# A change to a kernel

A Trainium2 kernel in Tile. Each change is traced through the code before it is run; then its result is given, and at the end why.

## The inputs

From the reference program:

~~~python
D_MODEL = 1024
BATCH = 1
SEQ = 256
DEPTH = 2
GRID_W = 64
CTX_LEN = 256
N_MIXERS = 3
D_FF = 4 * D_MODEL
DEEPNORM_ALPHA = (2 * DEPTH) ** 0.25
DEEPNORM_BETA = (8 * DEPTH) ** -0.25
LN_EPS = 1e-5
RMS_EPS = 1e-6
GLA_HEADS = 4
GLA_DK = D_MODEL // 2
GLA_DV = D_MODEL
GLA_HK = GLA_DK // GLA_HEADS
GLA_HV = GLA_DV // GLA_HEADS
GLA_RANK = 16
GLA_GATE_NORM = 16.0
GLA_CHUNK = 64
GLA_IN = 2 * GLA_DK + 2 * GLA_DV + 2 * GLA_RANK
SSD_DI = 2 * D_MODEL
SSD_HEADDIM = 64
SSD_HEADS = SSD_DI // SSD_HEADDIM
SSD_GROUPS = 8
SSD_REP = SSD_HEADS // SSD_GROUPS
SSD_STATE = 128
SSD_CONV = 5
SSD_CHUNK = 64
SSD_GN = SSD_GROUPS * SSD_STATE
SSD_CONV_DIM = SSD_DI + 2 * SSD_GN
SSD_IN = SSD_DI + SSD_CONV_DIM + 2 * SSD_HEADS
HY_ORDER = 2
HY_SHORT = 3
HY_EMB = 33
HY_FW = 64
HY_DECAY_TARGET = 1e-2
HY_FAST_DECAY = 0.3
HY_SLOW_DECAY = 1.5
HY_FILTER_GAIN = 0.05
HEAD_DIM = 64
ROPE_BASE = 10000.0
EPS = 1e-6
NEG_INF = -1e30
Q_BLOCK = 128
NA_HEADS = 8
NA_WIN_R = 8
NA_WIN_C = 16
def setup_inputs(seed=0):
    out = dict(first_inputs(seed))
    for name, value in second_inputs(seed + 1).items():
        if name != "x":
            out[name + "_2"] = value
    return out
def setup_inputs(seed=0):
    import zlib
    import numpy as np
    out = dict(_drawn_inputs(seed))
    spreads = {}
    factors = {'gla_b_a2': 5.122,
     'gla_norm': 8.0,
     'ssd_conv_b': 8.0,
     'ssd_d': 8.0,
     'ssd_norm': 8.0,
     'na_rpb_2': 8.0,
     'na_q_g_2': 8.0,
     'na_k_g_2': 8.0,
     'mla_cq_g_2': 8.0,
     'mla_ckv_g_2': 6.794,
     'mla_q_g_2': 8.0,
     'mla_k_g_2': 8.0,
     'diff_q_g_2': 8.0,
     'diff_k_g_2': 8.0,
     'diff_lk1_2': 5.045,
     'diff_lq2_2': 8.0,
     'diff_lk2_2': 3.063,
     'diff_subln_g_2': 3.768}
    for name, (base, spread) in spreads.items():
        noise = np.random.default_rng([zlib.crc32(name.encode()), seed]).standard_normal(out[name].shape)
        drawn = base * np.exp(spread * noise) if base else spread * noise
        out[name] = __import__('jax').numpy.asarray(drawn.astype(out[name].dtype))
    for name, factor in factors.items():
        out[name] = (out[name] * factor).astype(out[name].dtype)
    return out
~~~

## The kernel

This version passes the check below. Parts that the changes do not touch are left out, as marked.

~~~python
import math
from collections import deque
from contextlib import ExitStack, contextmanager
import numpy as np
import concourse.bass as bass
import concourse.tile as tile
from concourse import mybir
from concourse.masks import make_identity
F32 = mybir.dt.float32
F32R = mybir.dt.float32r
I32 = mybir.dt.int32
U8 = mybir.dt.uint8
AF = mybir.ActivationFunctionType
ALU = mybir.AluOpType
AX = mybir.AxisListType
# ... lines 16 to 28 stand in the diff
EPRIO = 500
FSTOP = 7
SBEG = 0
SLO = "gpsimd"
MPOOL = (1,)
NRT = 3
RTE = "sg"
GPRIO = 300
GF = 150
GFIN = 26
GPK = (1,)
# ... lines 40 to 48 left out
ORP, ORT = 0, (0, 1, 2, 3)
OWP = (100, 0)
FWP = (0, 0)
RPRIO = 1000
NRW = 1
ACCB, PSB = ("acc", 4), ("ps", 3)
GTS = "nak-naq-k0-k1-dk"
GTB = {n: ACCB for n in ("nak", "naq", "ckv", "cq", "q0", "k0", "q1", "k1", "dq", "dk")}
Q1, Q2, Q3, Q4 = "gpsimd", "gpsimd", "gpsimd", "gpsimd"
LOMIX = ("vector", "gpsimd")
B2LO = ("vector", "vector")
# ... lines 60 to 66 stand in the diff
SHQ, XB2 = 1, 18
XDA, XKA, XSA, RTA, YP = 0, 0, 0, 2, 1
GRATE = (0, 0.6, 0.6, 0.6)
GAINENG = "gpsimd"
CPRIO = 4000
D = 1024
KD = D // P
ALPHA = (2 * 2) ** 0.25
GLA_LEVELS = (64, 32, 16, 8, 4, 2, 1)
def _ku(kb, wd):
    return max(u for u in range(1, kb + 1) if kb % u == 0 and u * wd <= 1024)
def _tile_w(w, chunks, ku=None):
# ... lines 79 to 82 left out
    for wd in chunks:
        ku = ku0 or _ku(kb, wd)
        blk = w[:, c0:c0 + wd].reshape(kb // ku, ku, P, wd).transpose(0, 2, 1, 3)
        out.append(np.ascontiguousarray(blk).reshape(-1))
# ... lines 87 to 91 left out
def _snake_idx(n):
    idx = np.arange(n)
    g = idx.reshape(-1, 64).copy()
# ... lines 95 to 97 left out
def _gla_masks():
# ... lines 99 to 101 left out
    for c in GLA_LEVELS:
        B = (p // (2 * c)) * 2 * c + c
        f.append(np.where(p >= B, (t >= B) & (t <= p), (t > p) & (t <= B - 1)))
        b.append(np.where(p < B, (t >= p) & (t <= B - 1), (t >= B) & (t < p)))
    f.append(t <= p)
    b.append(t >= p)
# ... lines 108 to 112 left out
    for li, c in enumerate(GLA_LEVELS[2:]):
        same = (j // (2 * c)) == (i // (2 * c))
# ... lines 115 to 122 left out
OFF2 = {n: (1024 * sum(w for _, w in IN2[:i]), IN2[i][1]) for i, (n, _) in enumerate(IN2)}
# ... lines 124 to 132 left out
def host_block2(A, I):
# ... lines 134 to 144 left out
    for l in range(2):
# ... lines 146 to 148 left out
        A[f"win2{l}"] = _tile_w(I["w_in_2"][l], [w for _, w in IN2])
# ... lines 150 to 232 left out
class K:
    def __init__(self, tc, A, out, ctx, dbg=None):
# ... lines 235 to 240 left out
        self.bgtag = ("aps", 1)
# ... lines 242 to 244 left out
        self.cst = ctx.enter_context(tc.tile_pool(name="cst", bufs=1))
        self.per = ctx.enter_context(tc.tile_pool(name="per", bufs=1))
        self.sb = None
        self.dr = ctx.enter_context(tc.tile_pool(name="dr", bufs=1, space=bass.MemoryType.DRAM))
        self.hs = [self.dr.tile([P, D], F32, name=f"hs{t}") for t in range(2)]
        self.psp = ctx.enter_context(tc.tile_pool(name="psp", bufs=1, space=PSUM))
        self.ident = self.cst.tile([P, P], F32, name="ident")
        make_identity(nc, self.ident)
        self.ones = self.cst.tile([P, P], F32, name="ones")
        nc.vector.memset(self.ones, 1.0)
        self.mhalf = self.cst.tile([P, 4], F32, name="mhalf")
        nc.vector.memset(self.mhalf, -0.5)
        self.sel = self.cst.tile([P, 8], F32, name="sel")
        nc.vector.memset(self.sel, 0.0)
        for g in range(4):
            nc.vector.tensor_copy(out=self.sel[32 * g:32 * g + 32, :], in_=self.ident[32 * g:32 * g + 32, 32 * g:32 * g + 8])
    @contextmanager
    def phase(self, name):
        old = self.sb
        with self.tc.tile_pool(name=name, bufs=1, reuse_waits="tile") as pool:
            self.sb = pool
            yield
        self.sb = old
    @contextmanager
    def prio(self, d):
        self.tc.cur_priority += d
        yield
        self.tc.cur_priority -= d
    def t(self, shape, tag, bufs=2, dt=F32):
        self.n += 1
        return self.sb.tile(list(shape), dt, name=f"{tag}_{self.n}", tag=tag, bufs=bufs)
    def tp(self, shape, tag, bufs=2, dt=F32):
        self.n += 1
        return self.per.tile(list(shape), dt, name=f"{tag}_{self.n}", tag=tag, bufs=bufs)
    def tx(self, shape, tag, dt):
        self.n += 1
        return self.xp.tile(list(shape), dt, name=f"{tag}_{self.n}", tag=tag, bufs=self.xbufs)
    def ta(self, shape, tag, bufs=2):
        self.n += 1
        return self.adap.tile(list(shape), F32, name=f"{tag}_{self.n}", tag=tag, bufs=bufs)
    def ps(self, tag="ps", bufs=3, shape=(P, 512)):
        self.n += 1
        return self.psp.tile(list(shape), F32, name=f"{tag}_{self.n}", tag=tag, bufs=bufs)
# ... lines 288 to 290 left out
    def rsqrt(self, v, n, tag="rsq"):
# ... lines 292 to 302 left out
        for _ in range(3):
# ... lines 304 to 307 left out
    def rows(self, ap1, n, tag, bufs=1):
# ... lines 309 to 311 left out
    def unit(self, w, off, ku, wd, mode):
        with self.prio(-self.wprio):
            return self._unit(w, off, ku, wd, mode)
    def _unit(self, w, off, ku, wd, mode):
        nc = self.nc
        n = ku * wd
        raw = self.tp([P, 1024], "wr", 3)
        nc.sync.dma_start(out=raw[:, :n], in_=w[off:off + P * n].rearrange("(p f) -> p f", p=P))
# ... lines 320 to 323 left out
        nc.scalar.copy(out=hi[:, :n], in_=raw[:, :n])
        eng = self.loeng
        if eng == "mix":
            self.nlo = getattr(self, "nlo", 0) + 1
            eng = LOMIX[self.nlo % len(LOMIX)]
        getattr(nc, eng).tensor_tensor(out=lo[:, :n], in0=raw[:, :n], in1=hi[:, :n].bitcast(F32), op=ALU.subtract)
        return [(hi[:, i * wd:(i + 1) * wd], lo[:, i * wd:(i + 1) * wd]) for i in range(ku)]
    def gemm(self, w, off, kb, wd, x, jobs):
# ... lines 332 to 335 left out
        for kind, c0, nco, t0, nt, sink in jobs:
            nf = nt if kind == "F" else nco
            if free < nf:
                banks.append(dict(ps=self.ps("acc", 4), first=True, left=0))
                free = 512
            b = banks[-1]
            place.append((b, 512 - free, nf))
            b["left"] += 1
            free -= nf
        for g in range(kb // ku):
            parts = self.unit(w, off, ku, wd, x.mode)
            off += P * ku * wd
            for (kind, c0, nco, t0, nt, sink), (b, fo, nf) in zip(jobs, place):
                M = nco if kind == "F" else nt
                o = b["ps"][:M, fo:fo + nf]
                for i in range(ku):
# ... lines 352 to 361 left out
                    for ti, (wp, xp) in enumerate(terms):
# ... lines 363 to 367 left out
                        mm = nc.tensor.matmul(out=o, lhsT=wv if kind == "F" else xv, rhs=xv if kind == "F" else wv,
                                              start=b["first"], stop=fin and b["left"] == 0)
                        b["first"] = False
            self.anchor = mm.ins.name
            if self.rate:
                self.tick()
        for (kind, c0, nco, t0, nt, sink), (b, fo, nf) in zip(jobs, place):
            M = nco if kind == "F" else nt
            sink(b["ps"][:M, fo:fo + nf])
        return off
    def grow_x(self, x, nk, n):
        for _ in range(nk):
            x.h.append(self.tx([P, n], "xh", F32R if x.mode == "r3" else F32))
            if x.mode == "r3":
                x.l.append(self.tx([P, n], "xl", F32R))
# ... lines 383 to 385 left out
    def put_x(self, x, k, ps, affine=None, t0=0):
        nc = self.nc
        n = x.h[k].shape[1]
        if affine is None:
            h = x.h[k][:, t0:t0 + ps.shape[1]]
            nc.scalar.copy(out=h, in_=ps)
# ... lines 392 to 394 left out
        if x.mode == "r3" and all(bi == 0.0 for *_, bi in affine):
            for c0, c1, sc, _ in affine:
# ... lines 397 to 404 left out
        if x.mode == "r3":
            nc.scalar.copy(out=x.h[k], in_=f)
            nc.vector.tensor_tensor(out=x.l[k], in0=f, in1=x.h[k].bitcast(F32), op=ALU.subtract)
    def transposed(self, x, src, affine_of=None, k0=0):
        nc = self.nc
        nt = len(src)
        for i in range(src[0].shape[1] // P):
            p = self.ps()
            for t in range(nt):
                nc.tensor.transpose(p[:, t * P:(t + 1) * P], src[t][:, i * P:(i + 1) * P], self.ident)
            self.put_x(x, k0 + i, p[:, :nt * P], None if affine_of is None else affine_of(k0 + i))
    def silu_cols(self, cc, tag):
        nc = self.nc
        s = self.adap.tile([P, KD, 38], F32, name=tag)
        nc.vector.memset(s, 0.0)
        x = self.tp([P, KD, 2], "scx")
        th = self.tp([P, KD, 2], "sct")
        nc.sync.dma_start(out=x, in_=cc)
        nc.scalar.activation(out=th, in_=x, func=AF.Tanh, scale=0.5)
        nc.vector.scalar_tensor_tensor(out=th, in0=th, scalar=1.0, in1=x, op0=ALU.add, op1=ALU.mult)
        nc.vector.tensor_scalar(out=s[:, :, 6:8], in0=th, scalar1=0.5, scalar2=None, op0=ALU.mult)
        return s
# ... lines 427 to 494 stand in the diff
                mybir.DependencyClass.NoSync, mybir.DependencyReason.SCHED_ONLY), reason="not ahead of its unit")
    def ada(self, w, m, s, bt, sets, tag, plus=0.0, early=False, group=None):
        res = {si: self.cst.tile([P, KD], F32, name=f"{tag}_{m}_{si}") for si in sets}
        for half in range(2):
            dst = [(si, res[si][:, half * 4:half * 4 + 4]) for si in sets]
            self.bg.append(self.ada_chunk(w, 2 * m + half, s, bt, dst, plus, early, group or self.group(1)))
        return res
    def group(self, n):
        return dict(n=n, p=None, dst=[])
    def tick(self):
        self.owed = min(self.owed + self.rate, 8)
# ... lines 506 to 517 left out
    def row_load(self, d, tag="row", bufs=4, eng="sync"):
        r = self.t([P, D], tag, bufs)
        getattr(self.nc, eng).dma_start(out=r, in_=d.rearrange("k p -> (k p)").partition_broadcast(P))
        return r
    def col_to_dram(self, col, bank=("ps", 3)):
# ... lines 523 to 528 left out
        nc.scalar.copy(out=t, in_=p[:KD, :P])
        nc.sync.dma_start(out=d, in_=t)
        return d
    def row_halves(self, col):
# ... lines 533 to 535 left out
        for c in range(2):
            res.append(self.t([P, 512], "btg", NBTG))
            nc.sync.dma_start(out=res[c], in_=d[4 * c:4 * c + 4, :].rearrange("k p -> (k p)").partition_broadcast(P))
        return res
    def stats(self, r, t, half):
        if t not in self.st:
            self.st[t] = self.tp([P, 2, 6], "lnst", 4)
        self.nc.vector.bn_stats(out=self.st[t][:, half, :], in_=r[t][:, half * 512:(half + 1) * 512])
    def norm(self, r, ts, out=None):
# ... lines 545 to 547 left out
        for i, t in enumerate(ts):
# ... lines 549 to 554 left out
        for i, t in enumerate(ts):
            o = r[t] if out is None else out[i]
# ... lines 557 to 567 left out
    def fill_x(self, x, r, c0, cols):
        nc = self.nc
        sc, bi = cols
        for k in range(KD):
# ... lines 572 to 581 left out
            if x.mode == "r3":
                nc.scalar.copy(out=h, in_=f)
                nc.vector.tensor_tensor(out=x.l[k][:, c0:c0 + 256], in0=f, in1=h.bitcast(F32), op=ALU.subtract)
    def gain(self, r, i, eng=None, after=False):
        eng = eng or getattr(self.nc, GAINENG)
        g, b = self.rows(self.A["lng"][i, :], D, "row", 4), self.rows(self.A["lnb"][i, :], D, "row", 4)
        for x in r:
            o = eng.tensor_tensor(out=x, in0=x, in1=g, op=ALU.mult)
            if after:
                self.not_before(o)
            eng.tensor_tensor(out=x, in0=x, in1=b, op=ALU.add)
    def mod_cols(self, sh, sc1, i):
        nc = self.nc
        if i is None:
# ... lines 596 to 603 left out
    def ffn(self, l, h, u, gates, mode, between=None, later=None):
# ... lines 605 to 607 left out
        acc = [self.t([P, D], "facc", nt) for _ in range(nt)]
        off1 = off2 = 0
        self.rate = FRATE[l]
        self.wprio = FWP[l]
        for q in range(4):
# ... lines 613 to 615 left out
            for c in range(2):
                def sink(p, k, c0, hx=hx):
# ... lines 618 to 623 left out
                    else:
                        f = self.t([P, 512], "fsq", 2)
                        nc.scalar.activation(out=f[:, :n], in_=r[:, :n], func=AF.Square)
                        nc.scalar.copy(out=hx.h[k][:, cs], in_=f[:, :n])
# ... lines 628 to 637 left out
                if later is not None and q == c == 0:
                    later()
            for c in range(2):
                if nt == 4 and 2 * q + c >= FSTOP:
                    self.rate = 0
                def sink2(p, t):
                    cs = slice(c * 512, (c + 1) * 512)
                    a = acc[t][:, cs]
                    if q == 0:
                        nc.scalar.copy(out=a, in_=p)
                    elif q < 3:
                        nc.vector.tensor_tensor(out=a, in0=p, in1=a, op=ALU.add)
                    else:
# ... lines 651 to 653 left out
                        self.stats(acc, t, c)
# ... lines 655 to 659 left out
                if q == 3 and c == 1 and between is not None:
                    self.gemm(A[f"w2{l}"], off2, 8, 512, hx, jobs[:2])
                    between(acc)
# ... lines 663 to 666 left out
        return acc
    def gla(self, u, mode):
        nc, A = self.nc, self.A
        msk = []
        for d, nm in enumerate(("gm_f", "gm_b")):
# ... lines 672 to 675 left out
            msk.append(mr)
# ... lines 677 to 679 left out
        nc.vector.tensor_copy(out=onesr, in_=self.ones[:, :2])
# ... lines 681 to 692 left out
        def sink_a(p):
            for d in range(2):
                nc.scalar.copy(out=aT[32 * d:32 * d + 16, :], in_=p[32 * d:32 * d + 16, :])
        self.gemm(A["gwa"], 0, KD, 64, u, [("F", 0, 64, 0, 512, sink_a)])
        og = X(mode)
        off = 0
        def project(h):
            nonlocal off
# ... lines 701 to 705 left out
            def sink_vg(p, t):
                nc.scalar.copy(out=v[:, t, :], in_=p[:, 0:256])
# ... lines 708 to 711 left out
            jobs = [("F", 0, P, 0, 512, lambda p: nc.scalar.mul(out=qT, in_=p, mul=128 ** -0.5)),
                    ("F", P, P, 0, 512, lambda p: nc.scalar.copy(out=kT, in_=p))]
            off = self.gemm(A["gwin"], off, KD, 256, u, jobs)
            jobs = [("T", 0, 512, t * P, P, (lambda p, t=t: sink_vg(p, t))) for t in range(4)]
            off = self.gemm(A["gwin"], off, KD, 512, u, jobs)
            self.rate = 0
            return qT, kT, v, sg
        def decay(h):
            hs = slice(h * P, (h + 1) * P)
            hi, lo = [], []
            for d in range(2):
                if h % 2:
                    hi.append(self.tx([P, 512], "xh", F32R))
                    lo.append(self.tx([P, 512], "xl", F32R))
                else:
                    hi.append(self.t([P, 512], "glah", 2, F32R))
                    lo.append(self.t([P, 512], "glal", 2, F32R))
# ... lines 729 to 734 left out
            e = [self.tp([P, 512], "xtmp", 2) for _ in range(2)]
# ... lines 736 to 741 left out
            for d in range(2):
                nc.vector.scalar_tensor_tensor(out=e[d], in0=logits(d), scalar=0.0, in1=e[d], op0=ALU.min, op1=ALU.subtract)
                nc.scalar.copy(out=hi[d], in_=e[d])
                nc.vector.tensor_tensor(out=lo[d], in0=e[d], in1=hi[d].bitcast(F32), op=ALU.subtract)
            return [[(hi[d][:, t * P:(t + 1) * P], lo[d][:, t * P:(t + 1) * P]) for t in range(4)] for d in range(2)]
        def states(la, kT, v):
# ... lines 748 to 750 left out
            for n, (d, t) in enumerate(((0, 0), (0, 1), (0, 2), (1, 1), (1, 0), (1, 3))):
                for i, x in enumerate(la[d][t]):
# ... lines 753 to 763 left out
            for n, (d, t) in enumerate(nst):
                for i, x in enumerate(la[d][t]):
# ... lines 766 to 770 left out
            for d, order in ((0, (0, 1, 2)), (1, (1, 0, 3))):
                nxt = {0: 1, 1: 2, 2: 3} if d == 0 else {1: 0, 0: 3, 3: 2}
                prev = None
                for t in order:
# ... lines 775 to 779 left out
                    if prev is None:
                        nc.scalar.copy(out=s, in_=pkv[:, :256])
# ... lines 782 to 788 left out
        def factors(t, d, la, S, qT, kT):
# ... lines 790 to 792 left out
            for half in range(2):
                p = self.ps()
                for i, x in enumerate(la[d][t]):
                    nc.tensor.matmul(out=p, lhsT=x, rhs=msk[d][:, half * 512:(half + 1) * 512],
                                     start=i == 0, stop=i == 1)
                nc.scalar.activation(out=E[:, half * 512:(half + 1) * 512], in_=p, func=AF.Exp, scale=1.0 / 16)
# ... lines 799 to 802 left out
            for li, c in ((0, 64), (1, 32)):
                xv = E[:, li * P:(li + 1) * P].rearrange("p (n h c) -> p n h c", h=2, c=c)
                for hf in range(2):
                    src = qs if hf == 1 - d else ks
                    (nc.gpsimd if d in GPX else nc.vector).tensor_tensor(out=xv[:, :, hf, :], in0=xv[:, :, hf, :],
                                            in1=src.rearrange("p (n h c) -> p n h c", h=2, c=c)[:, :, hf, :],
                                            op=ALU.mult)
            return E, KE, QE
        def products(t, f, qT, kT):
            tt = slice(t * P, (t + 1) * P)
            pa = self.ps("aps", 1)
            for i in range(2):
                nc.tensor.matmul(out=pa[:, 0:P], lhsT=kT[:, tt], rhs=qT[:, tt], start=i == 0, stop=i == 1)
            for d, (E, KE, QE) in enumerate(f):
# ... lines 817 to 829 left out
        def attend(t, f, qT, kT, S, v, osb, ss):
# ... lines 831 to 833 left out
            nc.scalar.copy(out=AT, in_=pa[:, 0:P])
# ... lines 835 to 841 left out
            todo = [(qdec[d], S[d][t]) for d in range(2) if S[d][t] is not None] + [(AT, v[:, t, :])]
            for i, (a, b) in enumerate(todo):
                nc.tensor.matmul(out=po[:, :256], lhsT=a, rhs=b, start=i == 0, stop=i == len(todo) - 1)
            nc.scalar.copy(out=osb[:, t, :], in_=po[:, :256])
# ... lines 846 to 865 left out
        for h in range(4):
            ss = self.t([P, 4], "gss", 2)
            osb = self.t([P, 4, 256], "go", 1)
            for t in range(4):
# ... lines 870 to 873 left out
                for d in range(2):
# ... lines 875 to 877 left out
                    if t < 3:
                        with self.prio(-GPRIO + GF):
                            f.append(factors(t + 1, d, la, S, qT, kT))
                    elif h < 3:
                        with self.prio(-GPRIO + GF):
                            f.append(factors(0, d, la2, S2, *nxt[:2]))
# ... lines 884 to 897 left out
    def ssd_dt(self, u):
# ... lines 899 to 902 left out
        xb, r = (self.t([P, 4, P], "sM", 3)[:, :, :64] for _ in range(2))
        off = P * KD * 64
        raw = self.tp([P, 1024], "wr", 3)
        nc.sync.dma_start(out=raw[:, :512], in_=A["swin"][0:off].rearrange("(p f) -> p f", p=P))
        w = [self.t([P, 4, P], "srt", NRT, F32R).rearrange("p r c -> p (r c)") for _ in range(2)]
        nc.scalar.copy(out=w[0], in_=raw[:, :512])
        nc.vector.tensor_tensor(out=w[1], in0=raw[:, :512], in1=w[0].bitcast(F32), op=ALU.subtract)
        sb = self.t([P, 4, P], "sM", 3).rearrange("p r c -> p (r c)")
        for c0 in (0, 256):
            p = self.ps("acc", 4)
            for k in range(KD):
                for i, (a, b) in enumerate(((0, u.h), (0, u.l), (1, u.h))):
                    nc.tensor.matmul(out=p[:64, :256], lhsT=w[a][:, k * 64:(k + 1) * 64], rhs=b[k][:, c0:c0 + 256],
                                     start=k == i == 0, stop=k + 1 == KD and i == 2)
            nc.scalar.copy(out=sb[:64, c0:c0 + 256], in_=p[:64, :256])
# ... lines 918 to 922 left out
        e, q = (self.t([P, 4, P], "sL", 2)[:, :, :64] for _ in range(2))
# ... lines 924 to 940 left out
        one = self.ones
# ... lines 942 to 945 left out
        for n, (terms, d) in enumerate(zip(plan, dirs)):
            for i, (m, t) in enumerate(terms):
# ... lines 948 to 952 left out
        for n, t in enumerate((0, 1, 2, 0, 1, 3)):
# ... lines 954 to 956 left out
    def ssd(self, u, mode):
# ... lines 958 to 964 left out
        off = P * KD * 64
# ... lines 966 to 968 left out
        raw = self.grow_x(X(mode), 8, 512)
        for x in (0, 1):
            lst, dst = (raw.h, yx.h) if x == 0 else (raw.l, yx.l)
            for tl in lst:
                dst += [tl[:, 0:256], tl[:, 256:512]]
# ... lines 974 to 981 left out
        for g in range(8):
            hs = slice(g * 4, g * 4 + 4)
            xc = []
            def conv(p, j, s0, g=g, xc=xc):
# ... lines 986 to 997 left out
                if j == len(xc):
                    xc.append(self.t([P, 2, 256], "sxc", 8))
# ... lines 1000 to 1002 left out
            if g == 0:
                jobs = [("F", j * P, P, 0, 256, (lambda p, j=j: conv(p, j, 0))) for j in range(3)]
                with self.lo_on(LOENG):
                    self.gemm(A["swin"], off, KD, 512, u, jobs)
# ... lines 1007 to 1016 left out
            off = self.gemm(A["swin"], off, KD, 512, u, jobs + [last])
# ... lines 1018 to 1023 left out
            with self.lo_on(SLO, True):
                off = self.gemm(A["swin"], off, KD, 256, u, jobs)
            xw = {}
            btok, xd = [], []
            for t in range(4):
# ... lines 1029 to 1032 left out
                nc.scalar.copy(out=b, in_=p[:, 256:384])
                btok.append(b)
                px = p[:, 0:256].rearrange("p (r c) -> p r c", c=64)
                for n, tt in enumerate((0, 1, 2, 0, 1, 3)):
# ... lines 1037 to 1040 left out
                if t >= 2:
                    x = self.t([P, 4, 64], "sxd", 4)
                    nc.scalar.copy(out=x, in_=px)
                    w = self.t([P, 4, 64], "sxk", 2)
                    by_head(w, px, dsk[:, hs], XKA)
                    xd.append((x, w))
# ... lines 1047 to 1053 left out
            nc.scalar.copy(out=s0, in_=pst.rearrange("p (d c) -> p d c", d=2))
# ... lines 1055 to 1066 left out
            for t in range(2):
# ... lines 1068 to 1074 left out
                for d in range(2):
                    for i, x in enumerate((dah.bitcast(F32), dal)):
# ... lines 1077 to 1132 left out
    def out_resid(self, w, kb, x, h, gates, fac=None, between=None):
        nc = self.nc
        nt = len(h)
        res = [self.t([P, D], "yacc", nt) for _ in range(nt)]
        off = 0
        self.wprio = OWP[nt == 2]
        todo = []
        pool = fac is None and ORP
# ... lines 1141 to 1143 left out
        for c in range(2):
            cs = slice(c * 512, (c + 1) * 512)
            def sink(p, t, c=c, cs=cs):
                if fac is None:
                    if c == 0:
                        nc.scalar.copy(out=res[t][:, cs], in_=p)
# ... lines 1150 to 1165 left out
            if ORS and between is not None:
                todo.append((off, jobs))
                off += kb * P * 512
                continue
            if c == 1 and between is not None:
                self.gemm(w, off, kb, 512, x, jobs[:2])
                between(res)
                jobs = jobs[2:]
            off = self.gemm(w, off, kb, 512, x, jobs)
# ... lines 1175 to 1182 left out
    def block1(self, mode="r3", upto=99):
# ... lines 1184 to 1192 left out
        bt = [self.cst.tile([P, 48], F32, name=f"adabc{l}") for l in range(2)]
        for l in range(2):
            nc.scalar.dma_start(out=bt[l], in_=A[f"adabc{l}"])
        def load_x(tag, eng="sync"):
            xt = []
            for t in range(4):
                x = self.t([P, D], tag, 4)
                src = A["ctx"] if t < 2 else A["x"]
                getattr(nc, eng).dma_start(out=x, in_=src[(t % 2) * P:(t % 2 + 1) * P, :])
                xt.append(x)
            return xt
        ada = [A["ada0"], A["ada1"]]
        u = self.new_x(mode, KD, 512)
        with self.phase("start"):
            grp = self.group(4)
            scl = self.ada(ada[0], 1, s, bt[0], (0, 1), "am0", 1.0, True, grp)
            shf = self.ada(ada[0], 0, s, bt[0], (0, 1), "am0", 0.0, True, grp)
            self.finish(0)
            xt = load_x("H")
            for n in range(2):
                self.fill_x(u, xt[2 * n:2 * n + 2], n * 256, (scl[1 - n], shf[1 - n]))
        am = {}
        for m in range(2, 6):
# ... lines 1216 to 1221 stand in the diff
            self.bgtag = ("acc", 4)
            og = self.gla(u, mode)
            self.finish(GFIN)
            with self.prio(-RPRIO):
                rows = [self.col_to_dram(am[0, 2][i], ("acc", 4)) for i in range(2)]
            self.rate, self.bgtag = 0, ("aps", 1)
        with self.phase("ffn0"):
            gl, gc = (self.row_load(d, eng=RLQ) for d in rows)
            xt = load_x("H", RLQ)
            sh, sc = am[0, 3], am[0, 4]
            cols = [self.mod_cols(sh[i], sc[i], 0) for i in (1, 0)]
# ... lines 1233 to 1250 left out
            r = self.ffn(0, r, u, gates0, mode, between0, lambda r=r: self.gain(r, 0, after=True))
            u = u1
            self.norm_pair(u, r, 1, self.cols1[1])
            self.finish(12)
            for t in range(2):
                getattr(nc, Q4).dma_start(out=self.hs[t], in_=r[2 + t])
        if upto < 2:
            return
        with self.phase("ssd"):
            yx, fac = self.ssd(u, mode)
            self.rate = 0
# ... lines 1262 to 1274 stand in the diff
                    h[t].append(x)
            gl = self.row_of(am[1, 2][0])
            u = self.new_x(mode, KD, 512)
            self.ctx_to_x(u)
            r = self.out_resid(A["swout"], 16, yx, h, [gl, gl], fac)
            with self.prio(EPRIO):
                self.nak_ctx(u)
            self.close_xp()
            with self.tc.tile_pool(name="xpf", bufs=1, reuse_waits="tile") as self.xp:
                sh, sc = am[1, 3], am[1, 4]
                u = self.new_x(mode, KD, 256)
# ... lines 1286 to 1293 left out
            y = [self.ty() for _ in range(4)]
# ... lines 1295 to 1298 left out
            for t in range(2):
                self.dump(f"h4_{t}", y[2 + t])
                getattr(nc, Q3).dma_start(out=self.x2[0][2 + t], in_=y[2 + t])
            self.b_norm_to_x(u, y[2:], 256, sc[0])
        self.first2 = y, u
    def ctx_norm(self):
        nc = self.nc
        self.yt = [self.dr.tile([P, 256], F32, name=f"yt{k}") for k in range(KD)]
        y = [self.t([P, D], "yctx", 2) for _ in range(2)]
# ... lines 1308 to 1310 left out
        for k in range(KD):
# ... lines 1312 to 1315 left out
            nc.scalar.copy(out=f, in_=p[:, :256])
            nc.sync.dma_start(out=self.yt[k], in_=f)
    def ctx_to_x(self, u):
        nc = self.nc
        sc, bi = self.b_mod(0)[1]
        for k in range(KD):
# ... lines 1322 to 1329 left out
            nc.scalar.copy(out=h, in_=f)
            nc.vector.tensor_tensor(out=u.l[k][:, :256], in0=f, in1=h.bitcast(F32), op=ALU.subtract)
    def nak_ctx(self, u):
        nc = self.nc
        self.nak0 = [self.dr.tile([P, 512], F32, name=f"nak0_{t}") for t in range(2)]
        def sink(p, t):
            x = self.t([P, 512], "frelu", 2)
            nc.scalar.copy(out=x, in_=p)
            getattr(nc, Q4).dma_start(out=self.nak0[t], in_=x)
# ... lines 1339 to 1349 left out
        return self.yp.tile([P, D], F32, name=f"by_{self.n}", tag="by", bufs=4)
    def b_mod(self, l):
        am = self.am2[l]
        res = []
        for si in range(2):
            c = self.tp([P, KD], "bsc", 4)
            self.nc.vector.tensor_tensor(out=c, in0=am[1][si], in1=self.ng2[l], op=ALU.mult)
            res.append((c, am[0][si]))
# ... lines 1358 to 1361 left out
    def b_norm(self, y):
        nc = self.nc
        xa = self.tp([P, 2, 2], "bxa", 2)
        for t in range(2):
            for half in range(2):
                sq = self.tp([P, 512], "xtmp", 2)
                nc.scalar.activation(out=sq, in_=y[t][:, half * 512:(half + 1) * 512], func=AF.Square,
                                     accum_out=xa[:, half, t:t + 1])
# ... lines 1370 to 1374 left out
    def tcopy(self, out, in_):
        self.alt = getattr(self, "alt", 0) + 1
        if self.alt % TCN:
            self.nc.scalar.copy(out=out, in_=in_)
        else:
            self.nc.vector.tensor_copy(out=out, in_=in_)
    def gt(self, src, width, n, sink, bank=("acc", 4)):
        nc = self.nc
        for j in range(n):
            p = self.ps(*bank)
            for t, x in enumerate(src):
                nc.tensor.transpose(p[:width, t * P:(t + 1) * P], x[:, j * width:(j + 1) * width], self.ident)
            sink(j, p[:width, :len(src) * P])
    def b_in(self, l, name, toks, u, sink, split=False):
        off, wd = OFF2[name]
        def part(ts):
            jobs = [("T", 0, wd, t * P, P, (lambda p, t=t: sink(p, t))) for t in ts]
            self.gemm(self.A[f"win2{l}"], off, KD, wd, u, jobs)
# ... lines 1393 to 1398 left out
    def lo_on(self, eng, keep=False):
# ... lines 1400 to 1403 left out
        yield
# ... lines 1405 to 1409 left out
    def take_heads(self, p, raw, ss, i, g, dim):
        nc = self.nc
        if raw is not None:
            nc.scalar.copy(out=raw, in_=p)
# ... lines 1414 to 1421 left out
    def rope(self, v, tab, half):
        nc = self.nc
        g = v.shape[1]
        c = tab[:, None, 0:half].to_broadcast([P, g, half])
        s = tab[:, None, half:2 * half].to_broadcast([P, g, half])
        a, b = v[:, :, 0:half], v[:, :, half:2 * half]
        w = self.t([P, 128], "brw", 1) if g * half == 64 else self.t([P, 512], "brx", NBRX)
        w = [w[:, i * g * half:(i + 1) * g * half].rearrange("p (g d) -> p g d", d=half) for i in range(2)]
# ... lines 1430 to 1435 left out
    def groups(self, toks):
        toks = list(toks)
        g = [[i for i, t in enumerate(toks) if t < 2]] if toks[0] < 2 else []
        return g + [[i] for i, t in enumerate(toks) if t >= 2]
# ... lines 1440 to 1449 left out
    def scores(self, q, k, rows, g):
        nk = 512 // len(g)
        p = self.ps()
        for n, i in enumerate(g):
            for m, (a, b) in enumerate(((0, 0), (0, 1), (1, 0))):
# ... lines 1455 to 1478 left out
    def pv(self, e, g, vs, o):
        n = len(g)
        pt = self.e_transposed(e, n)
        for i, t in enumerate(g):
# ... lines 1483 to 1485 left out
    def b_qk(self, l, name, toks, u, raw, gain, rope=None, split=False, ctx=None):
# ... lines 1487 to 1492 left out
        if ctx is not None:
# ... lines 1494 to 1499 left out
        def fin():
            rs = self.head_rs(ss, 8 * len(toks), 64)
            for i, t in enumerate(toks):
                w = self.scale_heads(raw[i], rs, i, 8, 64)
                if rope is not None:
# ... lines 1505 to 1509 left out
            def sink(j, p):
                res.append(self.split(p, gain[1] if rope is not None else self.gc[:, gain:gain + 1]))
# ... lines 1512 to 1514 left out
    def b_v(self, l, name, u, split=False):
        v = [self.t([P, 512], "bv", 8) for _ in range(4)]
        rest = self.b_in(l, name, range(4), u, lambda p, t: self.nc.scalar.copy(out=v[t], in_=p), split)
        return (rest, v) if split else v
    def units(self, n, toks):
        gs = self.groups(toks)
        return [(j, g, g is gs[0], g is gs[-1]) for j in range(n) for g in gs]
    def ahead(self, units, first, second):
        todo = None
        for x in units:
            r = first(*x)
            if todo is not None:
# ... lines 1527 to 1529 left out
    def b_soft_core(self, n, toks, head, v, res, c0, bias=None):
        nc = self.nc
        sums, acc = {}, {}
        def first(j, g, new, end):
# ... lines 1534 to 1537 left out
            if bias is not None and toks[g[0]] >= 2:
                bt = bias(toks[g[0]] - 2, j)
                for h in range(2):
                    nc.vector.tensor_tensor(out=pair[h][:, 256:512], in0=pair[h][:, 256:512], in1=bt[:, h, :],
# ... lines 1542 to 1546 left out
            for h in range(2):
                for i in range(n):
                    e = es[h][:, i * (512 // n):(i + 1) * (512 // n)]
                    getattr(nc, ENORM[h]).tensor_scalar(out=e, in0=e, scalar1=rc[:, i, h:h + 1], scalar2=None, op0=ALU.mult)
            return es
        def second(j, g, new, end, es):
            if new:
                acc[j] = self.ps("aps", 1)
            po = acc[j]
# ... lines 1556 to 1564 left out
        self.ahead(self.units(n, toks), first, second)
    def b_na_core(self, l, ops, toks):
        qT, kT, v = ops
        res = [self.t([P, 512], "bo", 8) for _ in range(4)]
# ... lines 1569 to 1572 left out
    def na_bias(self, l, t, j):
        nc = self.nc
        bias = self.t([P, 2, 256], "bbias", NBB)
        getattr(nc, Q1).dma_start(out=bias, in_=self.A[f"rpb{l}"][t, :, 2 * j:2 * j + 2, :])
        nc.gpsimd.tensor_tensor(out=bias, in0=bias, in1=self.namask[:, t, None, :].to_broadcast([P, 2, 256]), op=ALU.add)
        return bias
    def b_lora(self, l, name, toks, u, raw, nk, g0, mode, kr=None):
# ... lines 1580 to 1583 left out
        def sink(p, t):
            i = toks.index(t)
            nc.scalar.copy(out=raw[i][:, :dim], in_=p[:, :dim])
            sq = self.t([P, 512], "bsq", NBSQ)
            nc.scalar.activation(out=sq[:, :dim], in_=p[:, :dim], func=AF.Square, accum_out=ss[:, i:i + 1])
            if kr is not None:
                nc.scalar.copy(out=kr[:, t, :], in_=p[:, dim:dim + 32])
# ... lines 1591 to 1602 left out
    def mla_fin(self, name, raw, ss, toks, gain, scale):
        nc = self.nc
        rs = self.head_rs(ss, 4 * len(toks), 96)
        for i, t in enumerate(toks):
# ... lines 1607 to 1611 left out
        def sink(j, p):
            res.append(self.split(p, scale))
        self.gt(raw[:len(toks)], 96, 4, sink, GTB[name])
        return res
    def b_mla_q(self, l, half, x, raw, toks):
# ... lines 1617 to 1620 left out
        self.gemm(self.A[f"wuq{l}"], half * 384 * 384, 3, 384, x, jobs)
        return lambda: self.mla_fin(f"q{half}", raw, ss, toks, 0, 96 ** -0.5)
    def b_mla_kv(self, l, half, x, raw, kr, v):
        nc = self.nc
        ss = self.t([P, 32], "bss", 4)
        def sink(p, t):
            pv = p.rearrange("p (h d) -> p h d", d=128)
            rv = raw[t][:, :384].rearrange("p (h d) -> p h d", d=96)
            nc.scalar.copy(out=rv[:, :, 0:64], in_=pv[:, :, 0:64])
            nc.vector.tensor_copy(out=rv[:, :, 64:96], in_=kr[:, t, None, :].to_broadcast([P, 4, 32]))
            nc.scalar.copy(out=v[t][:, half * 256:half * 256 + 256].rearrange("p (h d) -> p h d", d=64),
# ... lines 1632 to 1637 left out
        self.gemm(self.A[f"wukv{l}"], half * 256 * 512, 2, 512, x, jobs)
        return lambda: self.mla_fin(f"k{half}", raw, ss, list(range(4)), 96, 1.0)
    def b_mla_core(self, half, ops, toks, res):
        qT, kT, v = ops
        self.b_soft_core(2, toks, lambda j, h: (qT[2 * j + h], kT[2 * j + h], slice(0, 96)), v, res, 2 * half)
    def b_diff_core(self, l, ops, toks):
# ... lines 1644 to 1646 left out
        res = [self.t([P, 512], "bo", 8) for _ in toks]
        ss = self.t([P, 32], "bsd", 1)
        acc = {}
        def first(h, g, new, end):
# ... lines 1651 to 1654 left out
            for m in range(2):
                hp = slice(64 * m, 64 * m + 64)
                pair.append(self.scores(qT[h], kT[h], hp, g))
# ... lines 1658 to 1667 left out
        def second(h, g, new, end, e):
            if new:
                acc[h] = self.ps("aps", 1)
            po = acc[h]
# ... lines 1672 to 1674 left out
            for i in range(nt):
                o = res[i][:, h * P:(h + 1) * P]
                nc.scalar.copy(out=o, in_=po[:, i * P:(i + 1) * P])
                sq = self.t([P, 512], "bsq", NBSQ)
                nc.scalar.activation(out=sq[:, :P], in_=o, func=AF.Square, accum_out=ss[:, i * 4 + h:i * 4 + h + 1])
        self.ahead(self.units(4, toks), first, second)
# ... lines 1681 to 1685 left out
    def b_zt(self, l, b, u, toks):
        nc = self.nc
        off, wd = OFF2[f"z{b}"]
        n = len(toks) * P
        res = [self.t([P, 512], "btg", NBTG)[:, :n] for _ in range(4)]
# ... lines 1691 to 1695 left out
        self.gemm(self.A[f"win2{l}"], off, KD, wd, u, jobs)
# ... lines 1697 to 1707 left out
    def b_gate(self, o, sz):
        for a, b in zip(o, sz):
# ... lines 1710 to 1723 left out
    def b_merge_x(self, o, mode, bank=("acc", 4)):
# ... lines 1725 to 1763 left out
    def block2(self, mode="r3", upto=99):
# ... lines 1765 to 1768 left out
        if not hasattr(self, "first2"):
            self.open_xp2()
            y, u = [self.ty() for _ in range(4)], self.new_x(mode, KD, 512)
# ... lines 1772 to 1777 left out
        with self.phase("b2"):
# ... lines 1779 to 1784 left out
            for l in range(2):
# ... lines 1786 to 1819 left out
                mv = [self.t([P, 512], "bv", 8) for _ in range(4)]
                o1 = [self.t([P, 512], "bo", 8) for _ in range(4)]
# ... lines 1822 to 1833 left out
                raw = [self.t([P, 512], "braw", 4) for _ in range(4)] if BRAW else yb
# ... lines 1835 to 1863 left out
                gates = [self.row_halves(am[2][si]) for si in sorted(am[2])]
                def part(ts):
                    for c in range(2):
                        cs = slice(c * 512, (c + 1) * 512)
                        def sink(p, t):
                            g = gates[0][c] if t >= 2 else gates[1][c]
                            xr = self.t([P, 512], "bo", 8)
                            getattr(nc, Q2).dma_start(out=xr, in_=self.x2[l][t][:, cs])
# ... lines 1872 to 1874 left out
                            if l == 0:
                                getattr(nc, Q3).dma_start(out=self.x2[1][t][:, cs], in_=r)
                                self.dump(f"x2_{t}_{c}", r)
# ... lines 1878 to 1881 left out
                if l == 0:
                    ynew = [self.ty() for _ in range(4)]
# ... lines 1884 to 1890 left out
    def setup2(self):
        A, nc = self.A, self.nc
        xd = [[A["ctx2"][t * P:(t + 1) * P, :] for t in range(2)], []]
        for l in range(2):
            for t in range(2 if l == 0 else 4):
                xd[l].append(self.dr.tile([P, D], F32, name=f"x2_{l}_{t}"))
        self.x2 = xd
        self.ng2, self.bt2 = [], []
        for l in range(2):
            g = self.cst.tile([P, KD], F32, name=f"ng2{l}")
            nc.scalar.dma_start(out=g, in_=A[f"ng2{l}"])
            self.ng2.append(g)
            b = self.cst.tile([P, 24], F32, name=f"adabc2{l}")
            nc.scalar.dma_start(out=b, in_=A[f"adabc2{l}"])
            self.bt2.append(b)
        self.am2 = [[None] * 3, [None] * 3]
    def ada2(self):
        A = self.A
        s = self.silu_cols(A["cc2"], "s2")
        for l in range(2):
            grp = [self.group(4), self.group(2)]
            for m in range(3):
                sets = (0,) if (l, m) == (1, 2) else (0, 1)
                self.am2[l][m] = self.ada(A[f"ada2{l}"], m, s, self.bt2[l], sets, f"am2{l}", float(m == 1), False, grp[m // 2])
    def xacc(self, half, t):
        if half == 0 and t == 0:
            self.xa = self.t([P, 2, 4], "bxa", 2)
        return self.xa[:, half, t:t + 1]
    def gt2(self, x, src, half):
        n = len(src) * P
        self.gt([r[:, half * 512:(half + 1) * 512] for r in src], P, 4,
                lambda j, p: self.put_x(x, 4 * half + j, p, [(0, n, 0.5, 0.0)]), ("ps", 3))
# ... lines 1923 to 1953 left out
~~~

## The check

Each version is built for the chip and then run in the instruction-level simulator with its race detector on. The run must end, and the outputs must be finite and agree with the reference within bounds. A version can fail by a data race, a semaphore race, a deadlock, NaN or inf, wrong values, a read of memory that it has not written, or a refusal by the build. The simulator fills memory that was never written with NaN and refuses most reads of bytes that still belong to an earlier tile. Tile gives a tile its slot at its first write; tiles of one tag take their slots in the order in which the code first writes them, while other ready work may be reordered; a deadlock over slots is found when the kernel is built. The race detector takes semaphore waits and drains, with what follows from them, as order. Queue order serves between TensorE's matmuls and transposes, except in the row-tile case below; on another engine it does not order a compute instruction's write after an earlier compute instruction's read, whatever the distance. It also counts as data races, when nothing orders them, two engines on one PSUM bank and 32-partition quadrant, reads included; two matmuls from different row tiles of one tiling mode into one bank and quadrant; and two Pool instructions in which different Q7 cores both read or both write the same 16 partitions, the cores being counted from each operand's start partition. A wait on an engine's compute instruction covers its earlier compute instructions. Most reads of SBUF or PSUM bytes last written under another tensor's name are refused, padding included.

## Change 1, to the kernel above

~~~diff
--- before.py
+++ after.py
@@ -16,13 +16,11 @@
 PSUM = bass.MemoryType.PSUM
 P = 128
 WPRIO = 0
-FRATE = (1.8, 1)
+FRATE = (1.0, 1)
 SRATE = 1
-ONESET = 1
 PEY = 4
 VSPLIT = (0,)
 LOENG = "gpsimd"
-SDELAY = 1
 TCN = 4
 NBRX = 1
 GAH = 1
@@ -60,7 +58,6 @@
 BRAW = 1
 NBSQ = 2
 NBB = 2
-WRENG = "sync"
 VE, ME = "s", "g"
 ENORM = ("vector", "vector")
 NBTG, NBP, NQK, NBPT = 7, 3, 8, 2
@@ -427,68 +424,45 @@
     def ada_chunk(self, w, ch, s, bt, dst, plus, early, group):
         nc = self.nc
         off = ch * 1024 * 512
-        def load(i):
-            src = w[off + i * P * 1024:off + (i + 1) * P * 1024].rearrange("(p f) -> p f", p=P)
-            if early:
-                x = self.t([P, 1024], "wst", 14)
-                nc.sync.dma_start(out=x, in_=src)
-                return [x[:, :512], x[:, 512:]]
-            x = [self.ta([P, 512], "wrd", 4) for _ in range(2)]
+        b = bt[:, ch * 4:ch * 4 + 4]
+        tag = ("ps", 3) if early else self.bgtag
+        first, n = group["p"] is None, group["n"]
+        i = len(group["dst"])
+        group["dst"].append((dst, b, plus))
+        for half in range(2):
+            x = self.t([P, 2048], "wst", 7) if early else self.ta([P, 2048], "wrd", 1)
             for j in range(2):
-                self.not_before(getattr(nc, WRENG).dma_start(out=x[j], in_=src[:, j * 512:(j + 1) * 512]))
-            return x
-        b = bt[:, ch * 4:ch * 4 + 4]
-        if early or len(dst) > ONESET:
-            tag = ("ps", 3) if early else self.bgtag
-            first, n = group["p"] is None, group["n"]
-            i = len(group["dst"])
-            group["dst"].append((dst, b, plus))
-            for half in range(2):
-                raw = load(2 * half) + load(2 * half + 1)
-                if group["p"] is None:
-                    group["p"] = self.ps(*tag)
-                p = group["p"]
-                for g in range(4):
-                    nc.tensor.matmul(out=p[32 * g:32 * g + 32, :], lhsT=s[:, half * 4 + g, 6 - 2 * i:38 - 2 * i], rhs=raw[g],
-                                     start=first and half == 0, stop=i == n - 1 and half == 1)
-            if i < n - 1:
-                yield PEY
-                return
-            r = self.ta([P, 512], "adac", 2)
-            nc.scalar.copy(out=r, in_=p)
-            p = self.ps(*tag)
-            for j in range(4):
-                nc.tensor.matmul(out=p[:, 2 * n * j:2 * n * j + 2 * n], lhsT=r[:, j * P:(j + 1) * P], rhs=self.sel[:, :2 * n],
-                                 start=j == 0, stop=j == 3)
-            for i, (dst, b, plus) in enumerate(group["dst"]):
-                for si, d in dst:
-                    nc.vector.scalar_tensor_tensor(out=d, in0=p[:, 0:8 * n].rearrange("p (j s) -> p s j", j=4)[:, 2 * i + si, :],
-                                                   scalar=plus, in1=b, op0=ALU.add, op1=ALU.add)
-            yield PEY
+                o = off + (2 * half + j) * P * 1024
+                src = w[o:o + P * 1024].rearrange("(p f) -> p f", p=P)
+                d = nc.sync.dma_start(out=x[:, j * 1024:(j + 1) * 1024], in_=src)
+                if not early:
+                    self.not_before(d)
+            if group["p"] is None:
+                group["p"] = self.ps(*tag)
+            p = group["p"]
+            mms = []
+            for g in range(4):
+                mms.append(nc.tensor.matmul(
+                    out=p[32 * g:32 * g + 32, :], lhsT=s[:, half * 4 + g, 6 - 2 * i:38 - 2 * i],
+                    rhs=x[:, g * 512:(g + 1) * 512], start=first and half == 0, stop=i == n - 1 and half == 1))
+            self.tc.add_manual_dep(mms[0].ins, d.ins.name, mybir.DependencyInfo(
+                mybir.DependencyClass.Sync, mybir.DependencyReason.DATA), reason="starts with the others")
+            if half == 0:
+                yield PEY // 2
+        if i < n - 1:
+            yield PEY // 2
             return
-        acc = [self.ta([P, 512], "adac", 2) for _ in dst]
-        for k in range(KD):
-            if k % 2 == 0:
-                raw = load(k // 2)
-            x = raw[k % 2]
-            for a, (si, _) in zip(acc, dst):
-                c = s[:, k, 6 + si:7 + si]
-                if k == 0:
-                    nc.vector.tensor_scalar(out=a, in0=x, scalar1=c, scalar2=None, op0=ALU.mult)
-                else:
-                    nc.vector.scalar_tensor_tensor(out=a, in0=x, scalar=c, in1=a, op0=ALU.mult, op1=ALU.add)
-            yield len(dst)
-        for _ in range(SDELAY):
-            yield 2
-        p = self.ps(*self.bgtag)
-        for n, a in enumerate(acc):
-            for j in range(4):
-                mm = nc.tensor.matmul(out=p[:, n * 4 + j:n * 4 + j + 1], lhsT=a[:, j * P:(j + 1) * P],
-                                      rhs=self.ones[:, :1], start=True, stop=True)
-                if n == j == 0:
-                    self.not_before(mm)
-        for n, (_, d) in enumerate(dst):
-            nc.vector.scalar_tensor_tensor(out=d, in0=p[:, n * 4:n * 4 + 4], scalar=plus, in1=b, op0=ALU.add, op1=ALU.add)
+        r = self.ta([P, 512], "adac", 2)
+        nc.scalar.copy(out=r, in_=p)
+        p = self.ps(*tag)
+        for j in range(4):
+            nc.tensor.matmul(out=p[:, 2 * n * j:2 * n * j + 2 * n], lhsT=r[:, j * P:(j + 1) * P], rhs=self.sel[:, :2 * n],
+                             start=j == 0, stop=j == 3)
+        for i, (dst, b, plus) in enumerate(group["dst"]):
+            for si, d in dst:
+                nc.vector.scalar_tensor_tensor(out=d, in0=p[:, 0:8 * n].rearrange("p (j s) -> p s j", j=4)[:, 2 * i + si, :],
+                                               scalar=plus, in1=b, op0=ALU.add, op1=ALU.add)
+        yield PEY // 2
     def not_before(self, x):
         if self.anchor is not None:
             self.tc.add_manual_dep(x.ins, self.anchor, mybir.DependencyInfo(
@@ -1216,6 +1190,8 @@
             am[0, m] = self.ada(ada[0], m, s, bt[0], (0, 1), "am0", float(m == 4), False, self.group(2) if m == 5 else None)
         grp = self.group(4)
         for m, sets in ((0, (0, 1)), (1, (0, 1)), (2, (0,)), (3, (0,)), (4, (0,)), (5, (0,))):
+            if m in (2, 4):
+                grp = self.group(4)
             am[1, m] = self.ada(ada[1], m, s, bt[1], sets, "am1", float(m in (1, 4)), False, grp)
         self.ada2()
         with self.phase("gla"):
@@ -1262,13 +1238,14 @@
         with self.phase("ffn1"):
             self.finish(0)
             h = [[], []]
+            hw = self.ta([P, 2048], "wrd", 1)
             for c in range(2):
                 cs = slice(c * 512, (c + 1) * 512)
                 g, b = (self.ta([P, 512], "adac", 2) for _ in range(2))
                 nc.sync.dma_start(out=g, in_=A["lng"][1, cs].partition_broadcast(P))
                 nc.sync.dma_start(out=b, in_=A["lnb"][1, cs].partition_broadcast(P))
                 for t in range(2):
-                    x = self.ta([P, 512], "wrd", 4)
+                    x = hw[:, (2 * c + t) * 512:(2 * c + t + 1) * 512]
                     nc.sync.dma_start(out=x, in_=self.hs[t][:, cs])
                     nc.gpsimd.tensor_tensor(out=x, in0=x, in1=g, op=ALU.mult)
                     nc.gpsimd.tensor_tensor(out=x, in0=x, in1=b, op=ALU.add)
~~~

### Trace

1. Hunks in order.
 - Constants: `FRATE` first entry 1.8 to 1.0; `ONESET`, `SDELAY`, `WRENG` removed.
 - `ada_chunk`: the VectorE path is gone. Every chunk uses the grouped TensorE path. Tiles become `[P, 2048]` ("wst" 7, "wrd" 1), a Sync manual dependency is added, and there is a yield between the two halves.
 - `block1`: a fresh `self.group(4)` at m = 2 and m = 4.
 - `ffn1`: one `hw` tile of tag "wrd", cut into four 512-column slices.

2. Removed names. Printed uses of `ONESET`, `SDELAY` and `WRENG` lie only in removed lines. Left-out lines could use them, but nothing printed suggests it.

3. Space. "wst" was 14 × 1024 columns and is 7 × 2048. "wrd" was 4 × 512 and is 1 × 2048. Both totals are unchanged.

4. Group counts. Does every group receive exactly n chunks?
 - am[1]: m = 0,1 give 4 chunks to the first group, m = 2,3 four to the second, m = 4,5 four to the third.
 - am[0] m = 2..4 get `group or self.group(1)` per half, so n = 1. m = 5 gets `group(2)` with two halves.
 - `ada2`: m = 0,1 give 4 and m = 2 gives 2, including the one-set case at l = 1.
 - `len(group["dst"])` reaches n − 1 on the last chunk each time. The counts agree.

5. Columns. For i = 3 the slice is `s[:, k, 0:32]`; for i = 0 it is 6:38. The two live columns 6 and 7 land on rows 2i and 2i + 1 of each quadrant. For a one-set chunk, `for si, d in dst` reads only row 2i. Weights: `rhs=x[:, g*512:(g+1)*512]` with g = 2j + c equals the old `raw[g]`, and j = 0, 1 cover source blocks 2·half + j. The values match the old grouped path.

6. PSUM rules. The four matmuls have K = 128 and write quadrants 0, 32, 64, 96 of one bank: column tiles, not row tiles. The PSUM page of the Trainium skill says that `first_mm` clears bits per bank and quadrant. `first and half == 0` sets start once in each quadrant. `first` is a generator local, so it survives the new yield with its value. This holds.

7. The manual dependency. `mms[0]` waits on the second DMA `d`. It already reads x[:, :512] from the first DMA, so the edge only delays it. No cycle arises inside one half. Half 1's "wrd" DMA needs half 0's matmuls to finish, which do not depend on half 1.

8. `ffn1`. `hw` is taken after `self.finish(0)`, so no chunk is left to need the single "wrd" slot. Indices (2c + t)·512 are 0, 512, 1024, 1536: disjoint, each written by its DMA before the Pool operations read it. This closes.

9. The new yield. Which bank stays open over it? Formerly a `group(1)` chunk allocated p, ran both halves, copied p to r and did its second step without any yield. Now `if half == 0: yield PEY // 2` leaves p open with half 1 not yet issued. In the "gla" phase `self.bgtag = ("acc", 4)`, so p takes one of four "acc" slots, and the first six chunks there (am[0], m = 2..4) have n = 1.

10. What else uses "acc" in gla? `gemm` takes `self.ps("acc", 4)` per bank. In `project`, the wd = 256 gemm has two F jobs of 512 columns: two banks, `_ku(8, 256)` = 4, so two units and two ticks. The wd = 512 gemm has four T jobs of 512 columns: all four banks, `_ku(8, 512)` = 2, four units and four ticks. All four banks stay live until the sinks after the last unit.

11. By hand, head 1. `GRATE` gives 0.6 per tick; head 0 has rate 0. The body of `tick` past its first line is left out, as is the line that sets the rate in `project`. The printed `self.owed = min(self.owed + self.rate, 8)` and the yielded costs show a debt scheme. If a step runs when owed is positive, starting at 0: tick 1 (F unit 0) runs half 0 and leaves −1.4; ticks 2 and 3 give −0.8 and −0.2; tick 4 gives 0.4 and runs half 1. Ticks 3 to 6 belong to the T gemm. So p opens in the F gemm and half 1 is issued after T unit 1. A threshold of 1 gives half 0 at tick 2 and half 1 at tick 5: the same crossing. A threshold of 2 would give tick 4 and tick 7, which avoids the crossing here, so the hidden lines matter.

12. Slots at the crossing. The two F banks are released by their sinks. p holds one slot, and T banks t = 0, 1, 2 take the other three. The bank for t = 3 needs p's slot, since tiles of a tag are first written in code order and p was written earlier. p is released only after half 1's matmuls and `nc.scalar.copy(out=r, in_=p)`.

13. Can half 1 be scheduled ahead to free p? Its DMAs carry `self.not_before(d)`, a dependency on `self.anchor`, and `gemm` sets `self.anchor = mm.ins.name` before the tick. That mm is the last matmul of the unit, whose job loop ends with t = 3, so it writes the fourth T bank. Cycle: T's t = 3 matmul waits for p's slot; p's release waits for half 1's matmuls; these wait for half 1's DMAs; the DMAs may not be scheduled before T's t = 3 matmul. The dependency is NoSync SCHED_ONLY, but it binds the schedule, which is where slots are allotted.

14. Did the earlier grouped holds risk the same? Six chunks leave 32 − 6 = 26 = `GFIN`, so in gla all are groups of one, closed within one step before the change. Larger groups run after `self.bgtag` returns to ("aps", 1), a different bank from the gemms'. The hold over an "acc" gemm is therefore new.

15. Weighing. Values, ranges, PSUM flags and the `hw` slices hold. The one fault found is the open "acc" bank over the yield, meeting a four-bank gemm whose last matmul anchors the DMAs of the other half. The remaining doubt lies in the hidden `tick` lines, which decide where the halves fall. The forecast is a slot deadlock found at the build.

Verdict before the run: it deadlocks (chance of passing: 30 in 100).

### Result

The version deadlocked.

~~~text
DeadlockException: Deadlock detected!
Tile wh_226_1170 (needed by I-1172, InstTensorCopy from kernel.py::321) is waiting for a slot of tag 'wh' of pool 'per' (bufs=2); all of that tag's slots are held by wh_217_1094, wh_220_1124.
Tile wr_346_1816 (needed by I-1817, InstDMACopy from kernel.py::316) is waiting for a slot of tag 'wr' of pool 'per' (bufs=3); all of that tag's slots are held by wr_225_1168, wr_228_1198, wr_341_1778.
Tile acc_215_1091 (needed by I-1116, InstMatmult from kernel.py::365) is waiting for a slot of tag 'acc' of pool 'psp' (bufs=4); all of that tag's slots are held by acc_208_1051, acc_212_1088, acc_213_1089, acc_214_1090.
Tile gkx_264_1394 (needed by I-1395, InstTensorTensor from kernel.py::750) is waiting for a slot of tag 'gkx' of pool 'gla' (bufs=3); all of that tag's slots are held by gkx_255_1376, gkx_258_1382, gkx_261_1388.
Tile aps_325_1694 (needed by I-1695, InstMatmult from kernel.py::789) is waiting for a slot of tag 'aps' of pool 'psp' (bufs=1); all of that tag's slots are held by aps_301_1562.
If the tiles on a line above must be live at the same time, raise bufs= for their tag or give some of them another tag.
  line 1927, in kernel: with tile.TileContext(nc, schedule_with_timeline_sim=True) as tc:
~~~

## Trying a fix

Steps 9 to 13 found it: acc_208 is the group bank left open by the new yield, acc_212 to acc_214 are T banks 0 to 2, and acc_215 is bank 3, needed by I-1116. Half 1 comes only after the second T unit.

~~~diff
--- before.py
+++ after.py
@@ -427,4 +427,6 @@
         b = bt[:, ch * 4:ch * 4 + 4]
         tag = ("ps", 3) if early else self.bgtag
+        whole = tag[0] == "acc"
+        cost = PEY if whole else PEY // 2
         first, n = group["p"] is None, group["n"]
         i = len(group["dst"])
@@ -448,8 +450,8 @@
             self.tc.add_manual_dep(mms[0].ins, d.ins.name, mybir.DependencyInfo(
                 mybir.DependencyClass.Sync, mybir.DependencyReason.DATA), reason="starts with the others")
-            if half == 0:
-                yield PEY // 2
+            if half == 0 and not whole:
+                yield cost
         if i < n - 1:
-            yield PEY // 2
+            yield cost
             return
         r = self.ta([P, 512], "adac", 2)
@@ -463,5 +465,5 @@
                 nc.vector.scalar_tensor_tensor(out=d, in0=p[:, 0:8 * n].rearrange("p (j s) -> p s j", j=4)[:, 2 * i + si, :],
                                                scalar=plus, in1=b, op0=ALU.add, op1=ALU.add)
-        yield PEY // 2
+        yield cost
     def not_before(self, x):
         if self.anchor is not None:
~~~

The six chunks in gla have groups of one, so without the inner yield their bank opens and closes in one step and no T bank comes between; each is charged PEY, as before. Other chunks keep the split. Space and counts stay. The remaining risk is an "aps" group held longer in ffn0 or ssd against left-out code, or a fault of the single "wrd" slot hidden until now. Chance of passing: 77 in 100.

The patched version passed the check.

The run confirms that issuing both halves in one step removes the deadlock; the patched version was not run on a chip. The patch cures the fault and gives up the split for chunks that start under the "acc" tag. Elsewhere it stays. That six chunks run in "gla", all in groups of one, rests on the left-out `finish` and `tick`. A bank of its own would have to be taken from another tag: "acc", "ps" and "aps" take 4 + 3 + 1 = 8 banks, which is all of PSUM.

## Why change 1 failed

Deciding rule, from the code and the message: `acc` has 4 slots, and 1 + 4 = 5 tiles would have to be live. The open bank is freed only by work that `self.not_before(d)` orders after the second T unit's last matmul, and that matmul accumulates into the fourth T bank, which waits for the open bank's slot. The kernel before the change was protected because its grouped path had no yield between the halves, so a group of one opened and released its bank within one step.

On a chip. The build stops while the instructions are being ordered, so no program exists and nothing reaches a chip.

On a chip. The build stops while the instructions are being ordered, so no program exists and nothing reaches a chip.

The trace in hindsight. Steps 9 to 13 decided it and hold, and the passing patched version bears them out. Step 11 rested on the left-out body of `tick`. The name counter likely settles its doubt: half 0's bank, 208, stands directly before 209–211, which fit the second F unit's tiles, and the gap 222–224 after the second T unit's tiles fits half 1, as in its first case. Step 14 rested on the left-out `finish`; its count adds up, 8 + 12 + 12 = 32 chunks and 32 − 26 = 6.

To carry over. When a yield is added inside a background generator that holds a PSUM tile, count that tile together with the largest gemm that takes banks of its tag before the generator resumes. Then check whether a scheduling edge, here `not_before`, ties the generator's remaining work to a matmul of that gemm which needs the missing bank.
